# A change to a kernel

A Trainium2 kernel in Tile. Each change is traced through the code before it is run; then its result is given, and at the end why.

## The inputs

From the reference program:

~~~python
D_MODEL = 1024
BATCH = 1
SEQ = 256
DEPTH = 1
GLA_HEADS = 4
GLA_DK = D_MODEL // 2
GLA_DV = D_MODEL
GLA_DKH = GLA_DK // GLA_HEADS
GLA_DVH = GLA_DV // GLA_HEADS
GATE_RANK = 16
GATE_TAU = 16.0
CHUNK = 64
CONV_DIM = D_MODEL
CONV_WIDTH = 3
IN_SIZES = (GLA_DK, GLA_DK, GLA_DV, GATE_RANK, GLA_DV, CONV_DIM, CONV_DIM, CONV_DIM, D_MODEL, D_MODEL)
IN_COLS = sum(IN_SIZES)
IN_SPLITS = tuple(int(s) for s in np.cumsum(IN_SIZES)[:-1])
N_GROUPS = 8
EXPERTS_PER_GROUP = 8
N_EXPERTS = N_GROUPS * EXPERTS_PER_GROUP
TOP_K = 2
D_EXPERT = D_MODEL // 2
MOE_BLOCK = 256
EPS = 1e-6
kernel_name = "hybrid_gla_shortconv_hiermoe_adaln"
_drawn_inputs = setup_inputs
def setup_inputs(seed: int = 0) -> dict:
    key = jax.random.key(seed)
    ks = jax.random.split(key, 24)
    D, L = D_MODEL, DEPTH
    def nrm(k, shape, scale):
        return jax.random.normal(k, shape, jnp.float32) * scale
    return {
        "x": nrm(ks[0], (BATCH, SEQ, D), 1.0),
        "c": nrm(ks[1], (BATCH, D), 1.0),
        "mod_w": nrm(ks[2], (L, D, 6 * D), 0.5 * D ** -0.5),
        "mod_b": nrm(ks[3], (L, 6 * D), 0.02),
        "norm1_g": 1.0 + nrm(ks[4], (L, D), 0.02),
        "w_in": nrm(ks[5], (L, D, IN_COLS), D ** -0.5),
        "gate_w2": nrm(ks[6], (L, GATE_RANK, GLA_DK), GATE_RANK ** -0.5),
        "gate_b": nrm(ks[7], (L, GLA_DK), 0.1),
        "gla_norm_g": 1.0 + nrm(ks[8], (L, GLA_DV), 0.02),
        "conv_w": nrm(ks[9], (L, CONV_WIDTH, CONV_DIM), CONV_WIDTH ** -0.5),
        "w_gla_out": nrm(ks[10], (L, GLA_DV, D), GLA_DV ** -0.5),
        "w_conv_out": nrm(ks[11], (L, CONV_DIM, D), CONV_DIM ** -0.5),
        "w_out": nrm(ks[12], (L, D, D), D ** -0.5),
        "norm2_g": 1.0 + nrm(ks[13], (L, D), 0.02),
        "router_group_w": nrm(ks[14], (L, D, N_GROUPS), D ** -0.5),
        "router_group_b": nrm(ks[15], (L, N_GROUPS), 0.01),
        "router_expert_w": nrm(ks[16], (L, D, N_EXPERTS), D ** -0.5),
        "router_expert_b": nrm(ks[17], (L, N_EXPERTS), 0.01),
        "expert_w1": nrm(ks[18], (L, N_EXPERTS, D, D_EXPERT), D ** -0.5),
        "expert_w3": nrm(ks[19], (L, N_EXPERTS, D, D_EXPERT), D ** -0.5),
        "expert_w2": nrm(ks[20], (L, N_EXPERTS, D_EXPERT, D), D_EXPERT ** -0.5),
        "final_norm_g": 1.0 + nrm(ks[21], (D,), 0.02),
    }
def setup_inputs(seed=0):
    import zlib
    import numpy as np
    out = dict(_drawn_inputs(seed))
    spreads = {}
    factors = {'norm1_g': 5.977,
     'gate_w2': 3.72,
     'gate_b': 8.0,
     'gla_norm_g': 64.0,
     'norm2_g': 24.999,
     'router_group_b': 64.0,
     'router_expert_b': 64.0,
     'final_norm_g': 7.704}
    for name, (base, spread) in spreads.items():
        noise = np.random.default_rng([zlib.crc32(name.encode()), seed]).standard_normal(out[name].shape)
        drawn = base * np.exp(spread * noise) if base else spread * noise
        out[name] = __import__('jax').numpy.asarray(drawn.astype(out[name].dtype))
    for name, factor in factors.items():
        out[name] = (out[name] * factor).astype(out[name].dtype)
    return out
~~~

## The kernel

This version passes the check below.

~~~python
from contextlib import ExitStack
import concourse.bass as bass
import concourse.tile as tile
from concourse import mybir
from concourse._compat import with_exitstack
F32 = mybir.dt.float32
F32R = mybir.dt.float32r
BF = mybir.dt.bfloat16
I32 = mybir.dt.int32
U32 = mybir.dt.uint32
AF = mybir.ActivationFunctionType
OP = mybir.AluOpType
AX = mybir.AxisListType
D = 1024
KT = 8
TOK = 256
TT = 2
H = 4
NE = 64
CAP = 32
EPG = 4
NGRP = NE // EPG
NU = 12
NOV = 15
EPS = 1e-6
CB, CN1, CN2, CGG, CCW, CGB, NCOL = 0, 48, 56, 64, 72, 96, 100
class Stream:
    def __init__(self, nc, pool, ring, blocks, units):
        self.nc, self.pool, self.ring, self.blocks, self.units = nc, pool, ring, blocks, units
        self.nb, self.at, self.left = 0, {}, [0] * (ring.shape[1] // 4)
        self.tiles, self.tags, self.n = {}, {}, 0
    def bfree(self, i):
        if self.nb < len(self.blocks):
            key, src = self.blocks[self.nb]
            self.nb += 1
            self.at[key] = i
            self.nc.sync.dma_start(self.ring[:, i], src)
            return
        self.left[i // 4] += 1
        if self.left[i // 4] == 4:
            self.free(i // 4)
    def block(self, *key):
        return self.ring[:, self.at[key]]
    def bdone(self, *key):
        self.bfree(self.at.pop(key))
    def slot(self, tag):
        if isinstance(tag, int):
            return self.ring[:, 4 * tag:4 * tag + 4].rearrange("p a b -> p (a b)")
        return self.pool.tile([128, 4096], F32, name="unit", tag=tag)
    def free(self, tag):
        if self.n == len(self.units):
            return
        key, pieces = self.units[self.n]
        self.n += 1
        t = self.slot(tag)
        self.tiles[key], self.tags[key] = t, tag
        for dst, src in pieces:
            self.nc.sync.dma_start(dst(t), src)
    def done(self, key, keep=False):
        tag = self.tags.pop(key)
        del self.tiles[key]
        if not keep:
            self.free(tag)
        return tag
@with_exitstack
def trunk_kernel(ctx: ExitStack, tc: tile.TileContext, xT: bass.AP, c: bass.AP, modw: bass.AP,
                 cols: bass.AP, win: bass.AP, wgd: bass.AP, gw2: bass.AP, wr: bass.AP,
                 rb: bass.AP, fg: bass.AP, ew: bass.AP, out: bass.AP):
    nc = tc.nc
    V, S, T, G = nc.vector, nc.scalar, nc.tensor, nc.gpsimd
    sm = ctx.enter_context(tc.tile_pool(name="sm", bufs=1))
    big = ctx.enter_context(tc.tile_pool(name="big", bufs=1))
    pm = ctx.enter_context(tc.tile_pool(name="pm", bufs=1, space=bass.MemoryType.PSUM))
    pz_cm = tc.tile_pool(name="pz", bufs=1, space=bass.MemoryType.PSUM)
    pz = pz_cm.__enter__()
    ctx.enter_context(tc.manual_schedule())
    rot = {"m": 0, "z": 0}
    mring = [0, 1]
    def mt(*shape):
        i = mring[rot["m"] % len(mring)]
        rot["m"] += 1
        return pm.tile([128, *(shape or (512,))], F32, name="m", tag=f"M{i}")
    def zt(*shape):
        i = rot["z"] % 4
        rot["z"] += 1
        return pz.tile([128, *(shape or (2, TOK))], F32, name="z", tag=f"Z{i}")
    def bcast_rows(ap, n):
        return bass.AP(tensor=ap.tensor, offset=ap.offset, ap=[[0, 128], [1, n]])
    def fl(t):
        return t.rearrange("p a b -> p (a b)")
    worder = ["v0", "v1", "q", "k", "r0", "r1", "c0", "c1", "h0", "h1", "b0", "b1",
              "a0", "a1", "g0", "g1", "A0", "A1", "C0", "C1", "O0", "O1"]
    wpos = {n: i for i, n in enumerate(worder)}
    items = [("vA", "v0", i) for i in range(4)] + [("qA", "q", 0), ("qA", "q", 1)]
    items += [("vB", "v1", i) for i in range(4)] + [("qB", "q", 2), ("qB", "q", 3)]
    for n in worder[3:]:
        items += [(n[0], n, i) for i in range(4)]
    mods = [*range(18, 30), 40, 42, 43, 45, 46, 47, 48, 49, 50, 51, 53, 54, 55, 56, 58, 59, 60, 61, 62, 63]
    assert len(mods) == 32
    mod_at = {b: (4 + n // 4, n % 4) for n, b in enumerate(mods)}
    blocks = []
    for j in range(len(items) + 3):
        if j < len(items):
            kind, n, i = items[j]
            if kind[0] == "v":
                o = 2 * (kind == "vB")
                blocks += [(("m", o, i), modw[o, :, 1024 * i:1024 * i + 1024]),
                           (("m", o + 1, i), modw[o + 1, :, 1024 * i:1024 * i + 1024])]
            blocks.append((("w", n, i), win[wpos[n], :, 1024 * i:1024 * i + 1024]))
        if j - 3 in mod_at:
            m, i = mod_at[j - 3]
            blocks.append((("m", m, i), modw[m, :, 1024 * i:1024 * i + 1024]))
    units = []
    last = NGRP - 1
    for g in range(NGRP):
        for u in range(NU):
            if g < last or u < KT:
                units.append((("e", g, u), [(lambda t: t, ew[g, u])]))
                continue
            hh, fp = (u - KT) // 2, (u - KT) % 2
            pieces = []
            for i in range(2):
                f = KT + 2 * fp + i
                src = ew[g, f].rearrange("p (j d) -> p j d", j=EPG)[:, :, 512 * hh:512 * hh + 512]
                pieces.append((lambda t, i=i: t[:, 2048 * i:2048 * i + 2048].rearrange("p (j d) -> p j d", j=EPG),
                               src))
            units.append((("e", g, u), pieces))
    ring = big.tile([128, 16, 1024], F32, name="ring", tag="R")
    st = Stream(nc, big, ring, blocks, units)
    def unit(*u):
        return st.tiles[u].rearrange("p (b k) -> p b k", b=4)
    xt = big.tile([128, 4, 1024], F32, name="xt", tag="T5")
    cB, scr = xt[:, 2], xt[:, 3]
    xres = xt[:, 0:2].rearrange("p a (k t) -> p (a k) t", t=TOK)
    for i in range(2):
        nc.sync.dma_start(xres[:, 4 * i:4 * i + 4], xT[:, 4 * i:4 * i + 4])
    nc.sync.dma_start(cB, bcast_rows(c, D))
    colt = sm.tile([128, NCOL], F32, name="colt")
    S.dma_start(colt, cols)
    e11 = big.tile([128, 4096], F32, name="e11", tag="T11")
    smask = e11[:, 0:1024]
    wgt = e11[:, 1024:1280].rearrange("p (k r) -> p k r", k=KT)
    gw2t = e11[:, 1536:2048]
    gdt = e11[:, 2048:2304]
    jp = e11[:, 3072:3200].bitcast(I32)
    gt2 = sm.tile([128, 1024], F32, name="gt")
    wrt = gt2[:, 0:576].rearrange("p (k e) -> p k e", k=KT)
    rbt = gt2[:, 576:648]
    for i in range(16):
        st.bfree(i)
    G.iota(jp, pattern=[[1, 128]], base=0, channel_multiplier=-1)
    onesf = sm.tile([128, 128], F32, name="onesf")
    V.memset(onesf, 1.0)
    epsc = sm.tile([128, 1], F32, name="epsc")
    V.memset(epsc, EPS)
    onec = onesf[:, 0:1]
    ident = sm.tile([128, 128], F32, name="ident")
    V.tensor_scalar(ident, jp, 0.0, None, op0=OP.is_equal)
    cmask = sm.tile([128, 128], I32, name="cmask")
    V.tensor_scalar(cmask, jp, 0.0, None, op0=OP.is_ge)
    V.memset(cmask[0:64, 64:128], 0)
    tri = sm.tile([128, 128], BF, name="tri")
    V.tensor_scalar(tri, jp, 0.0, None, op0=OP.is_gt)
    onesb = sm.tile([128, 128], BF, name="onesb")
    V.memset(onesb, 1.0)
    io = sm.tile([128, 128], F32, name="io")
    G.iota(io, pattern=[[1, 128]], base=0, channel_multiplier=0, allow_small_or_imprecise_dtypes=True)
    iog = sm.tile([128, NGRP + 4], F32, name="iog")
    G.iota(iog, pattern=[[128, NGRP + 4]], base=0, channel_multiplier=0,
           allow_small_or_imprecise_dtypes=True)
    G.memset(smask, 1.0)
    G.memset(smask.rearrange("p (c t) -> p c t", t=64)[:, :, 0:1], 0.0)
    P1 = sm.tile([128, 2, TT, 128], F32, name="P1")
    G.memset(P1, 0.0)
    for h in range(H):
        G.memset(P1[32 * h:32 * h + 1, h // 2, h % 2], 1.0)
    scr2 = sm.tile([128, 256], F32, name="scr2")
    modc = sm.tile([128, 48], F32, name="modc")
    dum = sm.tile([128, 1], F32, name="dum")
    def mod_blk(i, b):
        V.scalar_tensor_tensor(scr, st.block("m", i, b), 1.0, cB, op0=OP.mult, op1=OP.mult,
                               accum_out=modc[:, 4 * i + b:4 * i + b + 1])
        st.bdone("m", i, b)
    def mod_add(i):
        s = slice(4 * i, 4 * i + 4)
        V.tensor_add(modc[:, s], modc[:, s], colt[:, CB + 4 * i:CB + 4 * i + 4])
    tmp = big.tile([128, 2, KT, TOK], F32, name="tmp", tag="T8")
    xnt, hf = tmp[:, 0], tmp[:, 1]
    A1 = sm.tile([128, KT], F32, name="A1")
    hhl = big.tile([128, 2, KT, TOK], F32R, name="hhl", tag="T4")
    hl = (hhl[:, 0], hhl[:, 1])
    b1 = sm.tile([128, KT], F32, name="b1")
    def xnorm(k):
        V.tensor_mul(xnt[:, k], xres[:, k], rstd1)
    def h_mod(k):
        i, b = k // 4, k % 4
        if k > 0:
            mod_blk(2 * i, b)
            mod_blk(2 * i + 1, b)
        S.activation(A1[:, k:k + 1], modc[:, 8 * i + b:8 * i + b + 1], AF.Identity,
                     scale=colt[:, CN1 + k:CN1 + k + 1], bias=b1[:, k:k + 1])
        sh = modc[:, 8 * i + 4 + b:8 * i + 5 + b]
        S.activation(sh, sh, AF.Identity, bias=colt[:, CB + 8 * i + 4 + b:CB + 8 * i + 5 + b])
        S.activation(hf[:, k], xnt[:, k], AF.Identity, scale=A1[:, k:k + 1], bias=sh)
        S.copy(hl[0][:, k], hf[:, k])
    def h_lo(k):
        V.tensor_sub(hl[1][:, k], hf[:, k], hl[0][:, k].bitcast(F32))
    V.tensor_mul(xnt[:, 0:4], xres[:, 0:4], xres[:, 0:4])
    S.activation(xnt[:, 4:8], xres[:, 4:8], AF.Square)
    S.activation(cB, cB, AF.Silu)
    S.activation(dum, epsc, AF.Sqrt)
    for n in (4, 2, 1):
        V.tensor_add(xnt[:, 0:n], xnt[:, 0:n], xnt[:, n:2 * n])
    ps = mt(2, 256)
    for tt in range(TT):
        T.matmul(ps[:, tt, 0:1], xnt[:, 0, 128 * tt:128 * tt + 128], onec, start=True, stop=True)
    rc = sm.tile([128, TT], F32, name="rc")
    S.activation(rc, ps[:, :, 0], AF.Sqrt, bias=epsc, scale=1.0 / D)
    for i in range(2):
        V.tensor_scalar(b1[:, 4 * i:4 * i + 4], colt[:, CB + 8 * i:CB + 8 * i + 4], 1.0, None, op0=OP.add)
    V.tensor_mul(b1, b1, colt[:, CN1:CN1 + 8])
    mod_blk(0, 0)
    V.reciprocal(rc, rc)
    pr1 = mt()
    for tt in range(TT):
        T.transpose(pr1[:, 128 * tt:128 * tt + 128], rc[:, tt:tt + 1].to_broadcast([128, 128]), ident)
    rstd1 = pr1[:, :TOK]
    mod_blk(1, 0)
    xnorm(0)
    P = {}
    for b, (kind, n, i) in enumerate(items):
        P.setdefault(n if kind[0] not in "vq" else kind, b)
    sp = {}
    def split_h(b):
        if b >= len(items):
            return
        kind, n, i = items[b]
        if b % 2 == 0:
            sp[b // 2] = big.tile([128, 2, 2, 1024], F32R, name="sp", tag=f"T{6 + b // 2 % 2}")
        S.copy(sp[b // 2][:, b % 2, 0], st.block("w", n, i))
    def split_l(b):
        if b >= len(items):
            return
        kind, n, i = items[b]
        t = sp[b // 2][:, b % 2]
        V.tensor_sub(t[:, 1], st.block("w", n, i), t[:, 0].bitcast(F32))
        st.bdone("w", n, i)
    PASSES = ((0, 0), (0, 1), (1, 0))
    def mm_blk(b, ps, rhs, k0=0, k1=KT, clear=True):
        t = sp[b // 2][:, b % 2].rearrange("p s (k m) -> p s k m", k=KT)
        for k in range(k0, k1):
            for n, (ws, rs) in enumerate(PASSES):
                T.matmul(ps, t[:, ws, k], rhs[rs][:, k], start=(clear and k == 0 and n == 0),
                         stop=(k == KT - 1 and n == 2), skip_group_check=True)
    def mm_q(b, kind, i, pq):
        t = sp[b // 2][:, b % 2].rearrange("p s (j k m) -> p s j k m", j=2, k=4)
        for j in range(2):
            for k in range(4):
                for n, (ws, rs) in enumerate(PASSES):
                    T.matmul(pq[i % 2][:, j], t[:, ws, j, k], hl[rs][:, k + 4 * (i // 2)],
                             start=(kind == "qA" and j == 0 and k == 0 and n == 0),
                             stop=(kind == "qB" and j == 1 and k == 3 and n == 2), skip_group_check=True)
    def mm_v(b, kk, pv):
        t = sp[b // 2][:, b % 2]
        for tt in range(TT):
            for n, (ws, rs) in enumerate(PASSES):
                for hh in range(2):
                    T.matmul(pv[tt][hh], hl[rs][:, kk, 128 * tt:128 * tt + 128],
                             t[:, ws, 512 * hh:512 * hh + 512],
                             start=(kk == 0 and n == 0), stop=(kk == 7 and n == 2))
    def prep(b):
        kind, n, i = items[b]
        k = 4 * (kind == "vB") + i
        if kind[0] == "v":
            h_mod(k)
        if b > 0:
            split_l(b - 1)
        split_h(b)
        if kind[0] == "v":
            if k < KT - 1:
                xnorm(k + 1)
            h_lo(k)
    def small_loads():
        nc.sync.dma_start(wgt, wgd)
        nc.sync.dma_start(gw2t, gw2)
    def late_loads():
        S.dma_start(wrt, wr)
        S.dma_start(rbt, bcast_rows(rb, 72))
    L = {}
    ga = big.tile([128, 4, H, TOK], F32, name="ga", tag="T9")
    gb = big.tile([128, 4, H, TOK], F32, name="gb", tag="T10")
    la, bb, eb, enb = (ga[:, i] for i in range(4))
    ekb, qt, kt_, ks = (gb[:, i] for i in range(4))
    decay = sm.tile([128, H, 4], F32, name="decay")
    b4 = bb.rearrange("p h (c t) -> p (h c) t", t=64)
    def gate0():
        ps = mt()
        for k in range(KT):
            j = k % 4
            T.matmul(ps[32 * j:32 * j + 32, :TOK], wgt[:, k], hf[:, k], start=(k < 4), stop=(k >= 4))
        L["pg"] = ps
    def gate0b():
        S.copy(gdt, L["pg"][:, :TOK])
    def gate1(i):
        ps = mt(2, TOK)
        for j in range(2):
            h = 2 * i + j
            T.matmul(ps[:, j], gw2t[:, 128 * h:128 * h + 128], gdt, start=True, stop=True)
        L["pg", i] = ps
    def gate1b():
        for h in range(H):
            S.activation(la[:, h], L["pg", h // 2][:, h % 2], AF.Identity, bias=colt[:, CGB + h:CGB + h + 1])
    def gate2():
        S.activation(bb, la, AF.Abs)
        S.activation(bb, bb, AF.Exp, scale=-1.0)
    def gate3():
        S.activation(bb, bb, AF.Ln, bias=onec)
    def gate4():
        V.scalar_tensor_tensor(la, la, 0.0, bb, op0=OP.min, op1=OP.subtract)
        V.tensor_tensor_scan(fl(bb), smask, fl(la), 0.0, op0=OP.mult, op1=OP.add)
    def gate5():
        S.activation(eb, bb, AF.Exp, scale=1.0 / 16)
    def gate6():
        V.tensor_sub(ekb.rearrange("p h (c t) -> p (h c) t", t=64),
                     b4[:, :, 63:64].to_broadcast([128, 16, 64]), b4)
        S.activation(enb, bb, AF.Exp, scale=-1.0 / 16)
    def gate7():
        V.tensor_copy(decay, eb.rearrange("p h (c t) -> p h c t", t=64)[:, :, :, 63])
        S.activation(ekb, ekb, AF.Exp, scale=1.0 / 16)
    def gla_setup():
        g2 = big.tile([128, 4, 1024], F32, name="gc", tag="T11")
        L["kst"] = g2[:, 0].rearrange("p (t d) -> p t d", t=2)
        L["at"] = g2[:, 1].rearrange("p (t h i) -> p t h i", t=2, h=H)
        for ch, i in ((1, 2), (2, 3), (3, 0)):
            L["S", ch] = g2[:, i].rearrange("p (h d) -> p h d", h=H)
        G.memset(g2[:, 1], 0.0)
    def gla_kst():
        L["pk"] = []
        for tt in range(TT):
            ps = mt(H, 128)
            for h in range(H):
                T.transpose(ps[:, h], ks[:, h, 128 * tt:128 * tt + 128], ident)
            L["pk"].append(ps)
    def gla_kst2():
        for tt in range(TT):
            S.copy(L["kst"][:, tt], fl(L["pk"][tt]))
    def gla_attn():
        L["pa"] = []
        for tt in range(TT):
            s = slice(128 * tt, 128 * tt + 128)
            ps = mt(H, 128)
            for h in range(H):
                T.matmul(ps[:, h], kt_[:, h, s], qt[:, h, s], start=True, stop=True)
            L["pa"].append(ps)
    def gla_attn2(tt):
        V.copy_predicated(L["at"][:, tt], cmask[:, None, :].to_broadcast([128, H, 128]), L["pa"][tt])
    def gla_state(ch):
        tt, r = ch // 2, slice(64 * (ch % 2), 64 * (ch % 2) + 64)
        L["ps"] = []
        for hp in range(2):
            ps = mt(2, 256)
            for j in range(2):
                h = 2 * hp + j
                T.matmul(ps[:, j], L["kst"][r, tt, 128 * h:128 * h + 128],
                         L["v"][r, tt, 256 * h:256 * h + 256], start=True, stop=True)
            L["ps"].append(ps)
    def gla_state2(ch):
        new = L["S", ch + 1]
        for h in range(H):
            if ch == 0:
                S.copy(new[:, h], L["ps"][h // 2][:, h % 2])
            else:
                V.scalar_tensor_tensor(new[:, h], L["S", ch][:, h], decay[:, h, ch:ch + 1],
                                       L["ps"][h // 2][:, h % 2], op0=OP.mult, op1=OP.add)
    def gla_o(h):
        ps = mt(2, TOK)
        vt = L["v"]
        for a in range(2):
            f = 256 * h + 128 * a
            for tt in range(TT):
                s = slice(128 * tt, 128 * tt + 128)
                T.matmul(ps[:, a, s], vt[:, tt, f:f + 128], L["at"][:, tt, h],
                         start=(a == 0 and tt == 0), stop=False, skip_group_check=True)
            for ch in range(1, 4):
                s = slice(64 * ch, 64 * ch + 64)
                T.matmul(ps[:, a, s], L["S", ch][:, h, 128 * a:128 * a + 128], qt[:, h, s],
                         start=False, stop=(a == 1 and ch == 3), skip_group_check=True)
        L["po", h] = ps
    def gla_o2(h):
        S.copy(L["o"][:, 2 * h:2 * h + 2], L["po", h])
        S.activation(L["osq"][:, 2 * h:2 * h + 2], L["po", h], AF.Square)
    def gla_ss():
        ps = mt()
        for a in range(2):
            for h in range(H):
                T.matmul(ps[32 * h:32 * h + 32, :TOK], onesf[:, :32], L["osq"][:, 2 * h + a],
                         start=(a == 0), stop=(a == 1))
        L["pr"] = ps
    def gla_ss2():
        S.activation(scr2, L["pr"][:, :TOK], AF.Sqrt, bias=epsc, scale=1.0 / 256)
    def gla_ss3():
        V.reciprocal(scr2, scr2)
    def gla_ss4():
        L["rso"] = []
        for h in range(H):
            if h % 2 == 0:
                L["rso"].append(mt(2, TOK))
            T.matmul(L["rso"][h // 2][:, h % 2], P1[:, h // 2, h % 2], scr2, start=True, stop=True)
    def o_norm(h):
        oT = L["o"]
        o = oT[:, 2 * h:2 * h + 2]
        V.tensor_mul(o, o, L["rso"][h // 2][:, h % 2:h % 2 + 1].to_broadcast([128, 2, TOK]))
        for k in (2 * h, 2 * h + 1):
            V.scalar_tensor_tensor(oT[:, k], oT[:, k], colt[:, CGG + k:CGG + k + 1], L["sr"][:, k],
                                   op0=OP.mult, op1=OP.mult)
    def put_h(dst, x, s):
        S.copy(dst[:, 0, s], x)
    def put_l(dst, x, s):
        V.tensor_sub(dst[:, 1, s], x, dst[:, 0, s].bitcast(F32))
    def o_split(h, f):
        if f is put_h and h == 0:
            L["ohl"] = big.tile([128, 2, KT, TOK], F32R, name="ohl", tag="T10")
        f(L["ohl"], L["o"][:, 2 * h:2 * h + 2], slice(2 * h, 2 * h + 2))
    def conv_tap0(s):
        for k in range(s.start, s.stop):
            S.activation(L["cu"][:, 1, k], L["cu"][:, 0, k], AF.Identity, scale=colt[:, CCW + 16 + k:CCW + 17 + k])
    def conv_taps(s):
        for k in range(s.start, s.stop):
            u, t = L["cu"][:, 0, k], L["cu"][:, 1, k]
            for j in (1, 0):
                d = 2 - j
                V.scalar_tensor_tensor(t[:, d:], u[:, :TOK - d], colt[:, CCW + 8 * j + k:CCW + 8 * j + k + 1],
                                       t[:, d:], op0=OP.mult, op1=OP.add)
    todo = {}
    def at(i, f, *a):
        todo.setdefault(i, []).append((f, a))
    def pre(i, f, *a):
        todo.setdefault((i, "pre"), []).append((f, a))
    at(3, small_loads)
    at(9, late_loads)
    at(9, gate0)
    pre(10, gate0b)
    at(10, gate1, 0)
    at(10, gate1, 1)
    pre(11, gate1b)
    pre(11, gate2)
    pre(11, gate3)
    pre(12, gate4)
    pre(12, gate5)
    pre(13, gate6)
    pre(14, gate7)
    r = P["r0"]
    pre(r + 1, gla_setup)
    pre(r + 2, gla_kst)
    pre(r + 2, gla_attn)
    pre(r + 3, gla_kst2)
    pre(r + 3, gla_attn2, 0)
    pre(r + 4, gla_attn2, 1)
    pre(r + 5, gla_state, 0)
    pre(r + 6, gla_state2, 0)
    pre(r + 6, gla_state, 1)
    pre(r + 7, gla_state2, 1)
    pre(r + 7, gla_state, 2)
    pre(r + 8, gla_state2, 2)
    pre(r + 9, gla_o, 0)
    pre(r + 9, gla_o, 1)
    pre(r + 10, gla_o2, 0)
    pre(r + 10, gla_o2, 1)
    pre(r + 10, gla_o, 2)
    pre(r + 10, gla_o, 3)
    pre(r + 11, gla_o2, 2)
    at(r + 11, gla_o2, 3)
    pre(r + 13, gla_ss)
    pre(r + 14, gla_ss2)
    pre(r + 15, gla_ss3)
    pre(r + 16, gla_ss4)
    for h in range(H):
        at(r + 17 + 2 * h, o_norm, h)
        at(r + 24 + 3 * h, o_split, h, put_h)
        at(r + 25 + 3 * h, o_split, h, put_l)
    for b, (m, i) in mod_at.items():
        at(b, mod_blk, m, i)
        if i == 3:
            at(b, mod_add, m)
    A2 = sm.tile([128, KT], F32, name="A2")
    B2 = modc[:, 24:32]
    rconst = sm.tile([128, 72], F32, name="rconst")
    ssq = sm.tile([128, TT, 4], F32, name="ssq")
    r8 = xt[:, 2:4].rearrange("p a b -> p (a b)")
    def pre_router():
        V.scalar_tensor_tensor(A2, modc[:, 32:40], 1.0, colt[:, CN2:CN2 + 8], op0=OP.add, op1=OP.mult)
        ps = mt()
        for k in range(KT):
            T.matmul(ps[:, :72], B2[:, k:k + 1].to_broadcast([128, 128]), wrt[:, k],
                     start=(k == 0), stop=(k == KT - 1))
        V.tensor_add(rconst, ps[:, :72], rbt)
        V.tensor_mul(wrt, wrt, A2[:, :, None].to_broadcast([128, KT, 72]))
        S.activation(dum, epsc, AF.Sqrt)
    at(74, pre_router)
    def x1_stats(q):
        pt = mt(TT, 2, 128)
        for j in range(2):
            for tt in range(TT):
                s = slice(128 * tt, 128 * tt + 128)
                k = 2 * q + j
                T.matmul(L["pl"][:, tt, :72], xres[:, k, s], wrt[:, k], start=(k == 0 and tt == 0),
                         stop=(k == 7), skip_group_check=True)
                T.transpose(pt[:, tt, j], xres[:, k, s], ident)
        for tt in range(TT):
            S.activation(scr2, fl(pt[:, tt]), AF.Square, accum_out=ssq[:, tt, q:q + 1])
        acc4 = L["acc"].rearrange("p t (q d) -> p t q d", q=4)
        S.copy(acc4[:, :, q], pt.rearrange("p t j d -> p t (j d)"))
    pv = [[zt(512) for _ in range(2)] for _ in range(TT)]
    pq = [pm.tile([128, 2, TOK], F32, name="m", tag=f"M{2 + i}") for i in range(2)]
    ps = None
    def conv_setup():
        L["cu"] = big.tile([128, 2, KT, TOK], F32, name="cu", tag="T11")
    def c_evac(s, ps):
        S.copy(L["cu"][:, 0, s], ps)
    def q_evac():
        for j in range(2):
            V.scalar_tensor_tensor(qt[:, 2 * j:2 * j + 2], pq[j], 128.0 ** -0.5, eb[:, 2 * j:2 * j + 2],
                                   op0=OP.mult, op1=OP.mult)
        mring[:] = [0, 1, 2, 3]
        rot["m"] = 0
    def k_evac(s, ps):
        V.tensor_mul(ks[:, s], ps, ekb[:, s])
        V.tensor_mul(kt_[:, s], ps, enb[:, s])
    def evac(b, kind, n, i, ps):
        half = int(n[1:] or 0)
        q = 2 * half + i // 2
        s = slice(2 * q, 2 * q + 2)
        if kind == "vB" and i == 3:
            t = big.tile([128, 2, 2048], F32, name="vo", tag="T8")
            L["v"] = t[:, 0].rearrange("p (t d) -> p t d", t=2)
            L["o"] = t[:, 1].rearrange("p (k t) -> p k t", k=KT)
            for tt in range(TT):
                for hh in range(2):
                    S.copy(L["v"][:, tt, 512 * hh:512 * hh + 512], pv[tt][hh])
        elif kind == "qB" and i == 3:
            at(b + 1, q_evac)
        if i % 2 == 0:
            return
        if kind == "k":
            pre(b + 1, k_evac, s, ps)
        elif kind == "r":
            if q == 0:
                t = big.tile([128, 2, KT, TOK], F32, name="so", tag="T9")
                L["sr"], L["osq"] = t[:, 0], t[:, 1]
            S.activation(L["sr"][:, s], ps, AF.Silu)
        elif kind == "c":
            if q == 0:
                pre(b + 1, conv_setup)
            pre(b + 1, c_evac, s, ps)
        elif kind == "h":
            V.tensor_mul(L["cu"][:, 0, s], L["cu"][:, 0, s], ps)
            at(b + 1, conv_tap0, s)
            at(b + 2, conv_taps, s)
        elif kind == "b":
            if q == 0:
                L["chl"] = big.tile([128, 2, KT, TOK], F32R, name="chl", tag="T9")
            x = L["cu"][:, 1, s]
            V.tensor_mul(x, x, ps)
            at(b + 1, put_h, L["chl"], x, s)
            at(b + 2, put_l, L["chl"], x, s)
            if q == 3:
                at(b + 2, st.free, "T11")
        elif kind in "ag":
            if kind == "a" and q == 0:
                L["sg"] = big.tile([128, 2, KT, TOK], F32, name="sg", tag="T8")
            S.activation(L["sg"][:, 0 if kind == "a" else 1, s], ps, AF.Sigmoid)
        elif kind == "A":
            V.tensor_mul(L["sg"][:, 0, s], L["sg"][:, 0, s], ps)
            if q == 3:
                st.free("T10")
        elif kind == "C":
            if q == 0:
                L["yhl"] = big.tile([128, 2, KT, TOK], F32R, name="yhl", tag="T4")
            y, t = L["sg"][:, 0, s], L["sg"][:, 1, s]
            V.tensor_mul(t, t, ps)
            V.tensor_add(y, y, t)
            put_h(L["yhl"], y, s)
            if q < 3:
                at(b + 1, put_l, L["yhl"], y, s)
            else:
                put_l(L["yhl"], y, s)
                at(b + 2, o_setup)
        elif kind == "O":
            for k in range(2 * q, 2 * q + 2):
                V.scalar_tensor_tensor(xres[:, k], ps[:, k % 2], modc[:, 16 + k:17 + k], xres[:, k],
                                       op0=OP.mult, op1=OP.add)
            at(b + 1, x1_stats, q)
    def o_setup():
        st.free("T9")
        wk = big.tile([128, 2, TT, D], F32, name="wk", tag="T8")
        L["acc"], L["h2"] = wk[:, 0], wk[:, 1]
        L["pl"] = mt(2, 128)
        mring.remove((rot["m"] - 1) % 4)
        rot["m"] = 0
    def run(b):
        for f, a in todo.pop(b, []):
            f(*a)
    pend = None
    nb = len(items)
    for b in range(3):
        prep(b)
    for b, (kind, n, i) in enumerate(items):
        if i % 2 == 0 and kind[0] not in "vq":
            ps = zt()
        early = items[min(b + 3, nb - 1)][0][0] in "vq"
        if b + 2 < nb and items[b + 2][1] == "q" and not early:
            split_l(b + 2)
        if early:
            prep(b + 3)
        else:
            split_h(b + 3)
        if pend:
            evac(b, *pend)
        run((b, "pre"))
        if not early:
            split_l(b + 3)
        run(b)
        if kind[0] == "v":
            mm_v(b, 4 * (kind == "vB") + i, pv)
        elif kind[0] == "q":
            mm_q(b, kind, i, pq)
        else:
            rhs = {"A": "ohl", "C": "chl", "O": "yhl"}.get(kind)
            rhs = hl if rhs is None else (L[rhs][:, 0], L[rhs][:, 1])
            if n == "O0" and i == 0:
                mm_blk(b, ps[:, 0], rhs, 0, 6)
                mm_blk(b + 1, ps[:, 1], rhs, 0, 6, clear=False)
                mm_blk(b, ps[:, 0], rhs, 6, 8)
            elif n == "O0" and i == 1:
                mm_blk(b, ps[:, 1], rhs, 6, 8)
            else:
                mm_blk(b, ps[:, i % 2], rhs)
        pend = (kind, n, i, ps)
    for t in ("T6", "T7", "T4"):
        st.free(t)
    run(nb)
    evac(nb, *pend)
    run(nb + 1)
    acc, h2 = L["acc"], L["h2"]
    assert not todo
    rs = sm.tile([128, 4], F32, name="rs")
    pl = L["pl"]
    V.tensor_reduce(rs[:, 2:4], ssq, axis=AX.X, op=OP.add)
    S.activation(rs[:, 0:2], rs[:, 2:4], AF.Sqrt, bias=epsc, scale=1.0 / D)
    V.reciprocal(rs[:, 0:2], rs[:, 0:2])
    o = [0]
    def scratch(*shape):
        n = 1
        for d in shape:
            n *= d
        t = r8[:, o[0]:o[0] + n]
        o[0] += n
        assert o[0] <= 2048
        if len(shape) == 2:
            t = t.rearrange("p (a b) -> p a b", a=shape[0])
        return t
    lg = scratch(2, 72)
    gm, gi = scratch(2, 8), scratch(2, 8).bitcast(U32)
    oh8, el = scratch(2, 8), scratch(2, 8)
    em, ei = scratch(2, 8), scratch(2, 8).bitcast(U32)
    gif, eid = scratch(2), scratch(2, 2)
    OO = scratch(4, 64).rearrange("p (t k) e -> p t k e", t=2)
    O1, O2 = OO[:, :, 0], OO[:, :, 1]
    prr = scratch(4, 64).rearrange("p (t k) e -> p t k e", t=2)
    pr = prr.rearrange("p t k e -> p (t k e)")[:, 0:128].rearrange("p (t e) -> p t e", t=2)
    big8 = scratch(2, 2)
    nm, ex, zz, pw = scratch(2, 2), scratch(2, 8), scratch(2, 2), scratch(2, 2)
    xb, incl, excl = scratch(64), scratch(64), scratch(64)
    ovs = scratch(2, 2)
    cnt = scratch(64)
    osum = sm.tile([128, 2, 64], BF, name="osum")
    rank = sm.tile([128, 2, 2], F32, name="rank")
    dst = sm.tile([128, 2, 2], F32, name="dst")
    dov = sm.tile([128, 2, 2], F32, name="dov")
    wt = sm.tile([128, 2, 2], F32, name="wt")
    dg = sm.tile([128, 4, NGRP], F32, name="dg")
    dgo = sm.tile([128, 4, 4], F32, name="dgo")
    ebi = sm.tile([128, 3, 16], I32, name="ebi")
    for tt in range(TT):
        V.scalar_tensor_tensor(lg[:, tt], pl[:, tt, :72], rs[:, tt:tt + 1], rconst, op0=OP.mult, op1=OP.add)
    for tt in range(TT):
        V.max(gm[:, tt], lg[:, tt, :8])
        V.max_index(gi[:, tt], gm[:, tt], lg[:, tt, :8])
    V.tensor_copy(gif, gi[:, :, 0])
    for tt in range(TT):
        S.activation(h2[:, tt], acc[:, tt], AF.Copy, scale=rs[:, tt:tt + 1])
    V.tensor_tensor(oh8, io[:, None, :8].to_broadcast([128, 2, 8]), gif[:, :, None].to_broadcast([128, 2, 8]),
                    op=OP.is_equal)
    V.tensor_mul(pr.rearrange("p t (g e) -> p t g e", g=8), lg[:, :, 8:72].rearrange("p t (g e) -> p t g e", g=8),
                 oh8[:, :, :, None].to_broadcast([128, 2, 8, 8]))
    V.tensor_reduce(el, pr.rearrange("p t (g e) -> p t e g", g=8), axis=AX.X, op=OP.add)
    for tt in range(TT):
        V.max(em[:, tt], el[:, tt])
        V.max_index(ei[:, tt], em[:, tt], el[:, tt])
    V.tensor_copy(eid, ei[:, :, 0:2])
    V.scalar_tensor_tensor(eid, gif[:, :, None].to_broadcast([128, 2, 2]), 8.0, eid, op0=OP.mult, op1=OP.add)
    V.tensor_tensor(OO, io[:, None, None, :64].to_broadcast([128, 2, 2, 64]),
                    eid[:, :, :, None].to_broadcast([128, 2, 2, 64]), op=OP.is_equal)
    V.tensor_add(osum, O1, O2)
    V.tensor_scalar(dst, eid, float(CAP), None, op0=OP.mult)
    pc = mt(4, 64)
    T.matmul(pc[:, 0], tri, osum[:, 0], start=True, stop=True)
    T.matmul(pc[:, 1], tri, osum[:, 1], start=True, stop=False)
    T.matmul(pc[:, 1], onesb, osum[:, 0], start=False, stop=True)
    T.matmul(pc[:, 2], onesb, osum[:, 0], start=True, stop=False)
    T.matmul(pc[:, 2], onesb, osum[:, 1], start=False, stop=True)
    S.copy(cnt, pc[:, 2])
    V.tensor_mul(prr, pc[:, 0:2, None, :].to_broadcast([128, 2, 2, 64]), OO)
    V.tensor_reduce(rank, prr, axis=AX.X, op=OP.add)
    V.tensor_scalar(big8, rank, float(CAP), 8192.0, op0=OP.is_ge, op1=OP.mult)
    V.tensor_add(dst, dst, rank)
    V.tensor_add(dst, dst, big8)
    V.tensor_sub(dg, dst.rearrange("p t k -> p (t k)")[:, :, None].to_broadcast([128, 4, NGRP]),
                 iog[:, None, 0:NGRP].to_broadcast([128, 4, NGRP]))
    pz_cm.__exit__(None, None, None)
    pa = ctx.enter_context(tc.tile_pool(name="pa", bufs=2, space=bass.MemoryType.PSUM))
    mring[:] = [(mring[0] + i) % 4 for i in range(4)]
    rot["m"] = 0
    def weights():
        V.tensor_scalar(nm[:, :, 0], gm[:, :, 0], -1.0, None, op0=OP.mult)
        V.tensor_scalar(nm[:, :, 1], em[:, :, 0], -1.0, None, op0=OP.mult)
        for tt in range(TT):
            S.activation(ex[:, tt], lg[:, tt, :8], AF.Exp, bias=nm[:, tt, 0:1], accum_out=zz[:, tt, 0:1])
            S.activation(ex[:, tt], el[:, tt], AF.Exp, bias=nm[:, tt, 1:2], accum_out=zz[:, tt, 1:2])
            S.activation(pw[:, tt], em[:, tt, 0:2], AF.Exp, bias=nm[:, tt, 1:2])
        V.reciprocal(zz, zz)
        for tt in range(TT):
            V.tensor_scalar(pw[:, tt], pw[:, tt], zz[:, tt, 1:2], None, op0=OP.mult)
        V.tensor_add(rs[:, 2:4], pw[:, :, 0], pw[:, :, 1])
        V.reciprocal(rs[:, 2:4], rs[:, 2:4])
        for tt in range(TT):
            V.tensor_scalar(wt[:, tt], pw[:, tt], rs[:, 2 + tt:3 + tt], zz[:, tt, 0:1], op0=OP.mult, op1=OP.mult)
    def overflow_tables():
        V.tensor_scalar(xb, cnt, float(CAP), None, op0=OP.is_gt)
        for m in range(2, 8):
            V.scalar_tensor_tensor(xb, cnt, float(CAP * m), xb, op0=OP.is_gt, op1=OP.add)
        V.tensor_tensor_scan(incl, onesf[:, :64], xb, 0.0, op0=OP.mult, op1=OP.add)
        V.tensor_sub(excl, incl, xb)
        for k, ot in enumerate((O1, O2)):
            for tt in range(TT):
                V.scalar_tensor_tensor(pr[:, tt], excl, 1.0, ot[:, tt], op0=OP.mult, op1=OP.mult,
                                       accum_out=ovs[:, tt, k:k + 1])
        V.scalar_tensor_tensor(dov, ovs, float(CAP), rank, op0=OP.mult, op1=OP.add)
        V.tensor_scalar(big8, rank, float(CAP), 8192.0, op0=OP.is_lt, op1=OP.mult)
        V.scalar_tensor_tensor(dov, dov, -float(CAP), big8, op0=OP.add, op1=OP.add)
        V.tensor_sub(dgo, dov.rearrange("p t k -> p (t k)")[:, :, None].to_broadcast([128, 4, 4]),
                     iog[:, None, 0:4].to_broadcast([128, 4, 4]))
        cmp = gt2[:, 0:NOV * 64].rearrange("p (b e) -> p b e", b=NOV)
        V.tensor_tensor(cmp, incl[:, None, :].to_broadcast([128, NOV, 64]),
                        io[:, :NOV, None].to_broadcast([128, NOV, 64]), op=OP.is_le)
        V.memset(ebi, 0)
        ef = fl(pr)[:, 0:NOV]
        V.tensor_reduce(ef, cmp, axis=AX.X, op=OP.add)
        V.tensor_scalar(ebi[:, 0, :NOV], ef, float(NE - 1), None, op0=OP.min)
        V.tensor_scalar(ebi[:, 1, :NOV], ebi[:, 0, :NOV], 2, None, op0=OP.arith_shift_right)
        V.tensor_scalar(ebi[:, 2, :NOV], ebi[:, 0, :NOV], 3, None, op0=OP.bitwise_and)
        V.tensor_copy(ebi[:, 0, 15:16], incl[:, 63:64])
    Pm = sm.tile([128, TT, 128], F32, name="Pm")
    gt, gT = gt2[:, 0:512], gt2[:, 512:1024].rearrange("p (f s) -> p f s", f=4)
    X = {}
    def slots(key, d, i):
        for k in range(2):
            for tt in range(TT):
                V.tensor_scalar(P1[:, k, tt], io, d[:, 2 * tt + k, i:i + 1], None, op0=OP.is_equal)
        V.tensor_add(Pm, P1[:, 0], P1[:, 1])
    def gather(key, i):
        xg = X["xg"][i % 2]
        for hh in range(2):
            ps = mt(4, 128)
            for k in range(4):
                for tt in range(TT):
                    f = 512 * hh + 128 * k
                    T.matmul(ps[:, k], h2[:, tt, f:f + 128], Pm[:, tt], start=(tt == 0), stop=(tt == 1))
            for k in range(4):
                kk = 4 * hh + k
                if k % 2 == 0:
                    S.activation(xg[:, kk], ps[:, k], AF.Identity, bias=B2[:, kk:kk + 1], scale=A2[:, kk:kk + 1])
                else:
                    V.tensor_scalar(xg[:, kk], ps[:, k], A2[:, kk:kk + 1], B2[:, kk:kk + 1],
                                    op0=OP.mult, op1=OP.add)
        X[key] = xg
    def slot_weights(key):
        for tt in range(TT):
            V.tensor_scalar(P1[:, 1, tt], P1[:, 1, tt], wt[:, tt, 1:2], None, op0=OP.mult)
            V.scalar_tensor_tensor(P1[:, 0, tt], P1[:, 0, tt], wt[:, tt, 0:1], P1[:, 1, tt],
                                   op0=OP.mult, op1=OP.add)
        ps = mt(TT, 128)
        for tt in range(TT):
            T.transpose(ps[:, tt], P1[:, 0, tt], ident)
        pwt = sm.tile([128, TT, 128], F32, name="pwt", bufs=2)
        S.copy(pwt, ps)
        X["w", key] = pwt
    def tile_mm(ps, lhsT, w, first, last):
        for hh in range(2):
            for j in range(EPG):
                T.matmul(ps[32 * j:32 * j + 32, 512 * hh:512 * hh + 512], lhsT[:, 32 * j:32 * j + 32],
                         w[:, j, 512 * hh:512 * hh + 512], start=first, stop=last)
    def l1_unit(ps, key, u, w):
        tile_mm(ps, X[key][:, u], w, u == 0, u == KT - 1)
    def act(ps):
        S.activation(gt, ps[:, 0:512], AF.Silu)
        V.tensor_mul(gt, gt, ps[:, 512:1024])
        p = mt(4, 128)
        for f in range(4):
            T.transpose(p[:, f], gt[:, 128 * f:128 * f + 128], ident)
        S.copy(gT, p)
    def l2_unit(ps, f, w):
        tile_mm(ps, gT[:, f], w, f == 0, f == 3)
    def evac_y(ps, hs=(0, 1)):
        s = slice(512 * hs[0], 512 * hs[-1] + 512)
        V.tensor_mul(X["y"][:, s], ps[:, s], X["g2r"][:, s])
    def combine(key, hs=(0, 1)):
        pwt = X["w", key]
        for hh in hs:
            for tt in range(TT):
                s = slice(512 * hh, 512 * hh + 512)
                ps = mt()
                T.matmul(ps, pwt[:, tt], X["y"][:, s], start=True, stop=True)
                V.tensor_add(acc[:, tt, s], acc[:, tt, s], ps)
    slots(0, dg, 0)
    X["xg"] = [xt[:, i].rearrange("p (k s) -> p k s", k=KT) for i in range(2)]
    X["y"], X["g2r"] = xt[:, 2], xt[:, 3]
    gather(0, 0)
    def after_start():
        weights()
        overflow_tables()
        S.activation(dum, epsc, AF.Silu)
    def after_start2():
        slot_weights(0)
        for hh in range(2):
            p = mt(4, 128)
            for k in range(4):
                cc = 40 + 4 * hh + k
                T.transpose(p[:, k], modc[:, cc:cc + 1].to_broadcast([128, 128]), ident)
            S.copy(X["g2r"][:, 512 * hh:512 * hh + 512], fl(p))
    def overflow(tag):
        n = nc.values_load(ebi[0:1, 0, 15:16], min_val=0, max_val=NOV)
        rows = ew.rearrange("g u p (j d) -> (g u p) j d", j=EPG)
        with tc.If(n > 0):
            for og in range(4):
                with tc.If(n > 4 * og):
                    nb = min(4, NOV - 4 * og)
                    regs = []
                    for j in range(nb):
                        b = 4 * og + j
                        regs.append((nc.sync.value_load(ebi[0:1, 1, b:b + 1], min_val=0, max_val=NGRP - 1),
                                     nc.sync.value_load(ebi[0:1, 2, b:b + 1], min_val=0, max_val=EPG - 1)))
                    def load(u):
                        t = st.slot(tag).rearrange("p (j d) -> p j d", j=EPG)
                        for j in range(EPG):
                            hi, lo = regs[min(j, nb - 1)]
                            nc.sync.dma_start(t[:, j:j + 1], rows[bass.ds(hi * (NU * 128) + u * 128, 128),
                                                                 bass.ds(lo, 1)])
                        return t
                    slots("o", dgo, og)
                    gather("o", 0)
                    slot_weights("o")
                    ps = pa.tile([128, D], F32, name="a")
                    for u in range(KT):
                        l1_unit(ps, "o", u, load(u))
                    act(ps)
                    ps = pa.tile([128, D], F32, name="a")
                    for f in range(4):
                        l2_unit(ps, f, load(KT + f))
                    evac_y(ps)
                    combine("o")
    OVG = NGRP - 3
    fgr = h2[:, 0]
    sq = h2[:, 1]
    for g in range(NGRP):
        if g == OVG:
            combine(g - 1)
            held = st.done(("e", g - 1, NU - 1), keep=True)
            overflow(held)
            slots(g, dg, g)
            gather(g, g)
            slot_weights(g)
            st.free(held)
        ps = pa.tile([128, D], F32, name="a")
        for u in range(KT):
            l1_unit(ps, g, u, unit("e", g, u))
            st.done(("e", g, u))
            if g == 0 and u == 0:
                after_start()
            if g == 0 and u == 3:
                after_start2()
            if u == 2 and g > 0 and g != OVG:
                combine(g - 1)
            if u == 4 and g + 1 < NGRP and g + 1 != OVG:
                slots(g + 1, dg, g + 1)
                gather(g + 1, g + 1)
                slot_weights(g + 1)
        if g == last:
            S.dma_start(fgr, bcast_rows(fg, D))
        act(ps)
        ps = pa.tile([128, D], F32, name="a")
        if g < last:
            for f in range(4):
                l2_unit(ps, f, unit("e", g, KT + f))
                if not (g + 1 == OVG and f == 3):
                    st.done(("e", g, KT + f))
            evac_y(ps)
    S.activation(dum, epsc, AF.Sqrt)
    for hh in range(2):
        for fp in range(2):
            w = st.tiles["e", last, KT + 2 * hh + fp].rearrange("p (i j d) -> p i j d", i=2, j=EPG)
            for i in range(2):
                f = 2 * fp + i
                for j in range(EPG):
                    T.matmul(ps[32 * j:32 * j + 32, 512 * hh:512 * hh + 512], gT[:, f, 32 * j:32 * j + 32],
                             w[:, i, j], start=(f == 0), stop=(f == 3))
            if hh == 1 and fp == 0:
                combine(last, (0,))
                for tt in range(TT):
                    S.activation(sq[:, 0:512], acc[:, tt, 0:512], AF.Square, accum_out=ssq[:, tt, 0:1])
        evac_y(ps, (hh,))
    combine(last, (1,))
    for tt in range(TT):
        S.activation(sq[:, 512:1024], acc[:, tt, 512:1024], AF.Square, accum_out=ssq[:, tt, 1:2])
        V.tensor_add(rs[:, tt:tt + 1], ssq[:, tt, 0:1], ssq[:, tt, 1:2])
        S.activation(rs[:, tt:tt + 1], rs[:, tt:tt + 1], AF.Sqrt, bias=epsc, scale=1.0 / D)
        V.reciprocal(rs[:, tt:tt + 1], rs[:, tt:tt + 1])
        V.scalar_tensor_tensor(acc[:, tt], acc[:, tt], rs[:, tt:tt + 1], fgr, op0=OP.mult, op1=OP.mult)
        nc.sync.dma_start(out[128 * tt:128 * tt + 128], acc[:, tt])
_INS = ["xT", "c", "modw", "cols", "win", "wgd", "gw2", "wr", "rb", "fg", "ew"]
def layouts(inp):
    import numpy as np
    a = {k: np.asarray(v) for k, v in inp.items()}
    def col(v):
        return v.reshape(-1, 128).T
    def fm(w):
        return w.reshape(KT, 128, 4, 128).transpose(1, 2, 0, 3).reshape(128, 4096)
    units = [(1, 0), (0, 0), (1, 1), (0, 1)] + [(ch, i) for ch in (2, 3, 4, 5) for i in range(2)]
    mw = a["mod_w"][0].reshape(D, 6, 2, 4, 128).transpose(1, 2, 4, 3, 0)
    mods = [mw[u].reshape(128, 4096) for u in units]
    modw = np.stack(mods)
    mb = a["mod_b"][0].reshape(6, 2, 512)
    mb = np.concatenate([mb[u] for u in units])
    cols = np.concatenate([col(mb), col(a["norm1_g"][0]), col(a["norm2_g"][0]), col(a["gla_norm_g"][0]),
                           col(a["conv_w"][0]), col(a["gate_b"][0])], axis=1)
    w = a["w_in"][0]
    win = [w[512 * i:512 * i + 512, 1024:2048].reshape(4, 128, D).transpose(1, 0, 2).reshape(128, 4096)
           for i in range(2)]
    wq = w[:, 0:512].reshape(2, 4, 128, 4, 128).transpose(2, 0, 3, 1, 4).reshape(128, 4096)
    win += [wq, fm(w[:, 512:1024])]
    for base in (2064, 4112, 5136, 3088, 6160, 7184):
        win += [fm(w[:, base + 512 * i:base + 512 * i + 512]) for i in range(2)]
    for n in ("w_gla_out", "w_conv_out", "w_out"):
        win += [fm(a[n][0][:, 512 * i:512 * i + 512]) for i in range(2)]
    w13 = np.concatenate([a["expert_w1"][0], a["expert_w3"][0]], axis=2).reshape(NGRP, EPG, KT, 128, 1024)
    w2 = a["expert_w2"][0].reshape(NGRP, EPG, 4, 128, 1024)
    ew = np.concatenate([w13, w2], axis=2).transpose(0, 2, 3, 1, 4).reshape(NGRP, NU, 128, 4096)
    rw = np.concatenate([a["router_group_w"][0], a["router_expert_w"][0]], axis=1)
    return {
        "xT": a["x"][0].T.reshape(KT, 128, TOK).transpose(1, 0, 2).reshape(128, KT, TOK),
        "c": a["c"][0],
        "modw": modw, "cols": cols, "win": np.stack(win),
        "wgd": np.pad(w[:, 2048:2064].reshape(KT, 128, 16).transpose(1, 0, 2), ((0, 0), (0, 0), (0, 16))),
        "gw2": np.tile(np.pad(a["gate_w2"][0], ((0, 16), (0, 0))), (4, 1)),
        "wr": rw.reshape(KT, 128, 72).transpose(1, 0, 2),
        "rb": np.concatenate([a["router_group_b"][0], a["router_expert_b"][0]]),
        "fg": a["final_norm_g"], "ew": ew,
    }
def kernel(**inputs):
    import numpy as np
    import concourse.bacc as bacc
    from concourse.bass_utils import run_bass_kernel_spmd
    nc = bacc.Bacc("TRN2", target_bir_lowering=False, num_devices=1)
    arrays, args = {}, {}
    for name, a in layouts(inputs).items():
        a = np.ascontiguousarray(a)
        arrays[f"in_{name}_dram"] = a
        args[name] = nc.dram_tensor(f"in_{name}_dram", a.shape, mybir.dt.from_np(a.dtype), kind="ExternalInput").ap()
    res = nc.dram_tensor("out_0_dram", (TOK, D), F32, kind="ExternalOutput").ap()
    with tile.TileContext(nc) as tc:
        trunk_kernel(tc, out=res, **args)
    r = run_bass_kernel_spmd(nc, [arrays], core_ids=[0])
    return r.results[0]["out_0_dram"].reshape(1, TOK, D)
~~~

## The check

Each version is built for the chip and then run in the instruction-level simulator with its race detector on. The run must end, and the outputs must be finite and agree with the reference within bounds. A version can fail by a data race, a semaphore race, a deadlock, NaN or inf, wrong values, a read of memory that it has not written, or a refusal by the build. The simulator fills memory that was never written with NaN and refuses most reads of bytes that still belong to an earlier tile. Tile gives a tile its slot at its first write; tiles of one tag take their slots in the order in which the code first writes them, while other ready work may be reordered; a deadlock over slots is found when the kernel is built. The race detector takes semaphore waits and drains, with what follows from them, as order. Queue order serves between TensorE's matmuls and transposes, except in the row-tile case below; on another engine it does not order a compute instruction's write after an earlier compute instruction's read, whatever the distance. It also counts as data races, when nothing orders them, two engines on one PSUM bank and 32-partition quadrant, reads included; two matmuls from different row tiles of one tiling mode into one bank and quadrant; and two Pool instructions in which different Q7 cores both read or both write the same 16 partitions, the cores being counted from each operand's start partition. A wait on an engine's compute instruction covers its earlier compute instructions. Most reads of SBUF or PSUM bytes last written under another tensor's name are refused, padding included.

## Change 1, to the kernel above

~~~diff
--- before.py
+++ after.py
@@ -95,7 +95,7 @@
     items += [("vB", "v1", i) for i in range(4)] + [("qB", "q", 2), ("qB", "q", 3)]
     for n in worder[3:]:
         items += [(n[0], n, i) for i in range(4)]
-    mods = [*range(18, 30), 40, 42, 43, 45, 46, 47, 48, 49, 50, 51, 53, 54, 55, 56, 58, 59, 60, 61, 62, 63]
+    mods = [10, 11, 12, 13, 14, *range(21, 33), 40, 42, 43, 45, 46, 47, 48, 49, 50, 51, 53, 54, 55, 56, 58]
     assert len(mods) == 32
     mod_at = {b: (4 + n // 4, n % 4) for n, b in enumerate(mods)}
     blocks = []
@@ -281,8 +281,8 @@
                 xnorm(k + 1)
             h_lo(k)
     def small_loads():
-        nc.sync.dma_start(wgt, wgd)
-        nc.sync.dma_start(gw2t, gw2)
+        S.dma_start(wgt, wgd)
+        S.dma_start(gw2t, gw2)
     def late_loads():
         S.dma_start(wrt, wr)
         S.dma_start(rbt, bcast_rows(rb, 72))
@@ -436,48 +436,48 @@
         todo.setdefault(i, []).append((f, a))
     def pre(i, f, *a):
         todo.setdefault((i, "pre"), []).append((f, a))
-    at(3, small_loads)
-    at(9, late_loads)
-    at(9, gate0)
-    pre(10, gate0b)
-    at(10, gate1, 0)
-    at(10, gate1, 1)
-    pre(11, gate1b)
-    pre(11, gate2)
-    pre(11, gate3)
-    pre(12, gate4)
-    pre(12, gate5)
-    pre(13, gate6)
-    pre(14, gate7)
-    r = P["r0"]
-    pre(r + 1, gla_setup)
-    pre(r + 2, gla_kst)
-    pre(r + 2, gla_attn)
-    pre(r + 3, gla_kst2)
-    pre(r + 3, gla_attn2, 0)
-    pre(r + 4, gla_attn2, 1)
-    pre(r + 5, gla_state, 0)
-    pre(r + 6, gla_state2, 0)
-    pre(r + 6, gla_state, 1)
-    pre(r + 7, gla_state2, 1)
-    pre(r + 7, gla_state, 2)
-    pre(r + 8, gla_state2, 2)
-    pre(r + 9, gla_o, 0)
-    pre(r + 9, gla_o, 1)
-    pre(r + 10, gla_o2, 0)
-    pre(r + 10, gla_o2, 1)
-    pre(r + 10, gla_o, 2)
-    pre(r + 10, gla_o, 3)
-    pre(r + 11, gla_o2, 2)
-    at(r + 11, gla_o2, 3)
-    pre(r + 13, gla_ss)
-    pre(r + 14, gla_ss2)
-    pre(r + 15, gla_ss3)
-    pre(r + 16, gla_ss4)
+    at(1, small_loads)
+    at(10, late_loads)
+    at(10, gate0)
+    pre(11, gate0b)
+    at(12, gate1, 0)
+    at(12, gate1, 1)
+    pre(13, gate1b)
+    pre(13, gate2)
+    pre(14, gate3)
+    pre(15, gate4)
+    at(15, gate5)
+    pre(16, gate6)
+    pre(16, gate7)
+    r = P["r0"] + 2
+    pre(r, gla_setup)
+    pre(r + 1, gla_kst)
+    pre(r + 1, gla_attn)
+    pre(r + 2, gla_kst2)
+    pre(r + 2, gla_attn2, 0)
+    pre(r + 3, gla_attn2, 1)
+    pre(r + 4, gla_state, 0)
+    pre(r + 5, gla_state2, 0)
+    pre(r + 5, gla_state, 1)
+    pre(r + 6, gla_state2, 1)
+    pre(r + 6, gla_state, 2)
+    pre(r + 7, gla_state2, 2)
+    pre(r + 8, gla_o, 0)
+    pre(r + 8, gla_o, 1)
+    pre(r + 9, gla_o2, 0)
+    pre(r + 9, gla_o2, 1)
+    pre(r + 9, gla_o, 2)
+    pre(r + 9, gla_o, 3)
+    pre(r + 10, gla_o2, 2)
+    at(r + 10, gla_o2, 3)
+    pre(r + 12, gla_ss)
+    pre(r + 13, gla_ss2)
+    pre(r + 14, gla_ss3)
+    pre(r + 15, gla_ss4)
     for h in range(H):
-        at(r + 17 + 2 * h, o_norm, h)
-        at(r + 24 + 3 * h, o_split, h, put_h)
-        at(r + 25 + 3 * h, o_split, h, put_l)
+        at(r + 16 + 2 * h, o_norm, h)
+        at(r + 23 + 3 * h, o_split, h, put_h)
+        at(r + 24 + 3 * h, o_split, h, put_l)
     for b, (m, i) in mod_at.items():
         at(b, mod_blk, m, i)
         if i == 3:
@@ -538,11 +538,11 @@
                 for hh in range(2):
                     S.copy(L["v"][:, tt, 512 * hh:512 * hh + 512], pv[tt][hh])
         elif kind == "qB" and i == 3:
-            at(b + 1, q_evac)
+            at(b + 4, q_evac)
         if i % 2 == 0:
             return
         if kind == "k":
-            pre(b + 1, k_evac, s, ps)
+            pre(17, k_evac, s, ps)
         elif kind == "r":
             if q == 0:
                 t = big.tile([128, 2, KT, TOK], F32, name="so", tag="T9")
@@ -550,8 +550,8 @@
             S.activation(L["sr"][:, s], ps, AF.Silu)
         elif kind == "c":
             if q == 0:
-                pre(b + 1, conv_setup)
-            pre(b + 1, c_evac, s, ps)
+                pre(b + 6, conv_setup)
+            pre(b + 6, c_evac, s, ps)
         elif kind == "h":
             V.tensor_mul(L["cu"][:, 0, s], L["cu"][:, 0, s], ps)
             at(b + 1, conv_tap0, s)
~~~

### Trace

1. Hunks in order.
- `mods`: new iterations for the 32 modulation blocks; touches `blocks`, the 16-block ring, `modc`.
- `small_loads`: `wgt`, `gw2t` (inside `e11`, tag T11) now load from the ACT queue.
- Schedule table: gates move later. `r` becomes `P["r0"] + 2`, while its offsets drop by one; touches M0-M3, T8, T9, T10, T11.
- `q_evac`: `b + 1` becomes `b + 4` (M2, M3, `mring`).
- `k_evac`: `pre(17)` (Z0, Z1, T10).
- `conv_setup`, `c_evac`: `b + 6` (Z tags, T11).

2. Numbering. Items: vA 0-3, q 4-5, vB 6-9, q 10-11, k 12-15, r 16-23, c 24-31, h 32-39, b 40-47, a 48-55, g 56-63, A 64-71, C 72-79, O 80-87. `evac(b, *pend)` handles item b-1 at iteration b, before `run((b, "pre"))` and `run(b)`. The old r is 16 and the new r is 18, so every GLA entry moves one iteration later.

3. `mods` count: 5 + 12 + 15 = 32, and the assert holds. `blocks` appends w(j), then the modulation block of j-3. Iteration b consumes w(b+3), then `mod_blk` at b, in the same order. The first addition is j = 13 (block m4,0 for b = 10) and the last is j = 61. The ring runs up to 16 blocks ahead of consumption, so `self.at[key]` is present at each use. `mod_add(11)` falls at 58, before `pre_router` at 74 and item O's use of `modc`.

4. Loads. `at(1, small_loads)` writes columns 1024:1280 and 1536:2048 of `e11`, disjoint from `smask` and `jp`. The readers come at 10 and 12, and both operands are plain DMA copies on an HWDGE queue. `late_loads` at 10 fills `gt2` well before 74.

5. `gate0` at 10 reads `hf`, half of `tmp` (T8). `evac` at 10 has already issued `S.copy(L["v"]...)` into `vo`, also T8. Is this a stale read or a cycle? The release of `tmp` depends on all its accessors, so the ACT copy waits for the PE matmuls of `gate0`. Those need `hf` (last written from `prep(9)`, iteration 6), `wgt` and M0 (read long before by the `rc` activation). PE has nothing ahead of them that needs the blocked copies. The passing code has the same cross-engine shape: at odd b, `split_h(b + 3)` on ACT takes the slot that `mm_blk(b)` on PE has yet to read. This resolves.

6. M tags. The initial `ps` is M0 and `pr1` M1; `gate0` takes M0; `gate1` at 12 takes M1, M0. `gate0b` at pre 11 reads M0 first, and `rstd1` was last used at iteration 6. `q_evac`, registered at 12 for 16, resets the ring with no `mt()` call between 13 and 16. Afterwards: kst M0, M1; attn M2, M3; state0 M0, M1; state1 M2, M3; state2 M0, M1; o0-o3 M2, M3, M0, M1; ss M2; rso M3, M0. Each earlier reader is issued in a prior iteration: `gla_o(2)` at pre 27 needs `gla_state2(2)` at pre 25.

7. Gates. la, bb and Exp come at pre 13, Ln at 14, the scan at pre 15, `eb` at 15, `ekb`, `enb` and `decay` at pre 16, `q_evac` at 16, `k_evac` at pre 17. Item 17's evac at 18 takes T9 for `so`; the last `ga` access is at 17. `gla_kst` and `gla_attn` at pre 19 read `ks`, `kt_`, `qt`, all written by then. `gla_setup` at 18 takes T11 after `gate4`'s last read of `smask`.

8. Odd iterations. ACT is held at `split_h(b + 3)` until PE finishes item b, so PE work issued in an odd b must not need that iteration's ACT work. At 19 it needs V results of 16 and 17; at 23 `gla_state(1)` needs `kst` of 20; at 27 nothing from ACT of 27; at 33 `gla_ss4` needs V of 32. None closes a loop.

9. Z tags for c. q0 is Z2 (item 24), read at pre 32, and item 32 rewrites Z2 in the matmul after it. q1 is Z3, read at 34 and rewritten at 34; q2 Z0 at 36; q3 Z1 at 38. All are even iterations, so ACT is not held on `sp`. The multiplies for h come at 34, 36, 38, 40, each after its `c_evac`. T11 is free of `gc` after 27.

10. T9 later: `o_norm(3)` at 40 last reads `sr`, and `chl` is first written at 43. T10: `ohl` is first written at 41, and `qt` was last read at 27.

11. T8 later. `vo` holds `L["o"]`, read by `o_split`. The new put_h is at r + 23 + 3h = 41, 44, 47, 50, and put_l at 42, 45, 48, 51. Item 49 (kind a, q = 0) is evacuated at 50: `L["sg"] = big.tile(... tag="T8")`, then at once `S.activation(L["sg"]...)`. Which comes first on ACT? `evac` precedes `run(50)`, so the Sigmoid write of `sg` precedes `S.copy(dst[:, 0, s], x)` for h = 3, which still reads `vo`. The Sigmoid needs T8 released, and the release needs that later ACT copy and the put_l of 51.

12. Before the change, put_h(3) was at 49 and only put_l(3), on V, was at 50. V could reach it, since `split_l(53)` needs only `split_h(53)`, which is ahead of the Sigmoid. Now V's put_l(3) at 51 also sits behind `split_l(54)`, which needs `split_h(54)` on ACT, behind the Sigmoid. Both releases of `vo` lie behind the instruction that waits for them.

13. Could reordering save it? The kernel enters `tc.manual_schedule()`, which suggests that each engine's code order is kept. Were the ready copy, and `split_h(54)` after it, hoisted over the Sigmoid, the loop would open. The printed lines do not settle this; step 5's case needs only cross-engine progress, never a swap within ACT.

14. Weighing: data, banks and coverage close everywhere else. The one fault is the T8 slot cycle at iteration 50, which the build would meet first, as a deadlock over slots. The alternative is a pass, should ready ACT work be allowed past a blocked first write. The forecast is deadlock.

Verdict before the run: it deadlocks (chance of passing: 24 in 100).

### Result

The version deadlocked.

~~~text
DeadlockException: Deadlock detected!
Tile sg_1844 (needed by I-1845, InstActivation from kernel.py::571) is waiting for a slot of tag 'T8' of pool 'big' (bufs=1); all of that tag's slots are held by vo_431.
If the tiles on a line above must be live at the same time, raise bufs= for their tag or give some of them another tag.
  line 980, in kernel: with tile.TileContext(nc) as tc:
~~~

## Trying a fix

Steps 11 and 12 found this fault. The waiting I-1845 is the Sigmoid that first writes `sg_1844`; `vo_431` holds T8's only slot because both splits of h = 3 still follow. Returning them to iterations 49 and 50, without undoing the gate schedule, supplies the release.

~~~diff
--- before.py
+++ after.py
@@ -477,6 +477,6 @@
     for h in range(H):
         at(r + 16 + 2 * h, o_norm, h)
-        at(r + 23 + 3 * h, o_split, h, put_h)
-        at(r + 24 + 3 * h, o_split, h, put_l)
+        at(r + 22 + 3 * h, o_split, h, put_h)
+        at(r + 23 + 3 * h, o_split, h, put_l)
     for b, (m, i) in mod_at.items():
         at(b, mod_blk, m, i)
~~~

With `r` at 18, put_h falls at 40, 43, 46, 49 and put_l one later. The last ACT read of `vo` precedes the Sigmoid, and V's put_l at 50 needs only `split_h(53)`, issued before it. `o_norm(0)` at 34 precedes put_h(0), and `o_norm(3)` at 40 precedes put_h(3). `ohl` takes T10 at 40, after `qt`'s last read at 27. No tile grows. The remaining risk is a fault that the build's stop concealed; the later tag handovers keep their old order. Chance of passing: 88 in 100.

The patched version passed the check.

The run confirms that moving both splits one iteration earlier cures the slot cycle; the patched version was not run on a chip. It adds no wait, and gives up only the change's one-iteration delay of the splits. The sentence above, that V's put_l at 50 "needs only `split_h(53)`", is false: put_l also reads the high part that put_h writes at 49, ahead of the Sigmoid. Issuing the Sigmoid after the splits would be another place to mend.

## Why change 1 failed

The deciding rule comes from the check: a tile takes its slot at first write, so, where each engine keeps its code order and the tag has no other slot, no remaining use of the holder may stand behind that write, either on the same engine or through another engine that waits for it. Here put_h(3) is behind it on ACT, and put_l(3) on V is behind it through `split_h(54)` and through the high part that put_h(3) writes. That ACT keeps code order is inferred from `manual_schedule()` and agrees with the message. In the original kernel `r` was 16, so the last ACT reader of `vo` ran at 49, one iteration before `sg` was first written.

On a chip. The build stops while the instructions are being ordered, so no program exists and nothing reaches a chip.

The trace in hindsight. Step 11 decided it by noticing that `evac` precedes `run(50)`, and step 12 added that `put_l` at 51 is caught too.

One step is false. Step 6 says "`rstd1` was last used at iteration 6". The last `xnorm(7)` is issued in `prep(8)`, which runs at iteration 5; `prep(9)` at iteration 6 has k = 7 and issues none. Nothing depended on it.

Step 13 left open whether a ready ACT copy might be hoisted over the blocked Sigmoid; the result indicates that it was not. Step 5's doubt about the same tag, `gate0` reading `hf` after the `vo` copies are issued, closes as well: the build reached `sg`, and the patched version keeps `at(10, gate0)`. No second fault showed.

To carry over. When a change shifts deferred work in a manually scheduled kernel, compare the iteration of each tile's last reader with the first write of the next tile on its tag. Where the reader is issued after the write, in the same iteration or a later one, check whether it can still run while the write waits. It cannot when it follows the write on the same engine, or when it needs, directly or through another engine, something that does. A later reader on another engine is safe when neither it nor anything ahead of it on its engine needs, directly or through another engine, the write or something behind the write, as with `gate0` in step 5.
